# A change to a kernel

A Trainium2 kernel in raw Bass. Each change is traced through the code before it is run; then its result is given, and at the end why.

## The inputs

From the reference program:

~~~python
D_MODEL = 1024
BATCH = 1
SEQ = 128
DEPTH = 2
DEC_BATCH = 1
DEC_SEQ = 256
PAST_LEN = 128
GRID_W = 64
N_HEAD_A = 4
HD_A = 64
DV_A = 2 * HD_A
WIDTH_A = N_HEAD_A * DV_A
N_HEAD_B = 4
DK_B = 128
DV_B = 128
WIDTH_B = N_HEAD_B * DV_B
N_HEAD_C = 8
N_KV_C = 2
HD_C = 64
WIDTH_C = N_HEAD_C * HD_C
N_BRANCH = 3
D_FF = 2816
CHUNK = 64
Q_BLOCK = 128
ROPE_THETA = 10000.0
EPS = 1e-6
COL_SIZES = (
    N_HEAD_A * 2 * HD_A, N_HEAD_A * 2 * HD_A, WIDTH_A,
    N_HEAD_B * DK_B, WIDTH_B, N_HEAD_B * DK_B, N_HEAD_B * DK_B, WIDTH_B,
    WIDTH_C, N_KV_C * HD_C, N_KV_C * HD_C,
    N_BRANCH * D_MODEL,
)
COL_SPLITS = tuple(int(s) for s in np.cumsum(COL_SIZES)[:-1])
D_IN = int(sum(COL_SIZES))
kernel_name = 'hybrid_diffusion_prefix_trunk_step'
_drawn_inputs = setup_inputs
def setup_inputs(seed: int = 0) -> dict:
    key = jax.random.key(seed)
    ks = jax.random.split(key, 32)
    nrm = jax.random.normal
    f32 = jnp.float32
    d = D_MODEL
    return {
        'x_prompt': nrm(ks[0], (BATCH, SEQ, d), f32),
        'x_sample': nrm(ks[1], (DEC_BATCH, DEC_SEQ, d), f32),
        'c': nrm(ks[2], (DEC_BATCH, d), f32),
        'cache_a_k': nrm(ks[3], (DEC_BATCH, DEPTH, PAST_LEN, N_HEAD_A, 2 * HD_A), f32),
        'cache_a_v': nrm(ks[4], (DEC_BATCH, DEPTH, PAST_LEN, N_HEAD_A, DV_A), f32),
        'state_hgrn': nrm(ks[5], (DEC_BATCH, DEPTH, 2, N_HEAD_B, DK_B, DV_B), f32),
        'cache_c_k': nrm(ks[6], (DEC_BATCH, DEPTH, PAST_LEN, N_KV_C, HD_C), f32),
        'cache_c_v': nrm(ks[7], (DEC_BATCH, DEPTH, PAST_LEN, N_KV_C, HD_C), f32),
        'c_ctx': nrm(ks[8], (d,), f32),
        'ada_w': nrm(ks[9], (DEPTH, d, 9 * d), f32) * d ** -0.5,
        'ada_b': 0.02 * nrm(ks[10], (DEPTH, 9 * d), f32),
        'norm_pre': 1.0 + 0.05 * nrm(ks[11], (DEPTH, 3, d), f32),
        'norm_post': 1.0 + 0.05 * nrm(ks[12], (DEPTH, 3, d), f32),
        'ffn_gate': nrm(ks[13], (DEPTH, 2, d, D_FF), f32) * d ** -0.5,
        'ffn_up': nrm(ks[14], (DEPTH, 2, d, D_FF), f32) * d ** -0.5,
        'ffn_down': nrm(ks[15], (DEPTH, 2, D_FF, d), f32) * D_FF ** -0.5,
        'w_in': nrm(ks[16], (DEPTH, d, D_IN), f32) * d ** -0.5,
        'diff_lambda': 0.1 * nrm(ks[17], (DEPTH, 4, HD_A), f32),
        'diff_subln': 1.0 + 0.05 * nrm(ks[18], (DEPTH, DV_A), f32),
        'hgrn_lb': 0.5 * nrm(ks[19], (2, DEPTH, N_HEAD_B * DK_B), f32),
        'hgrn_gnorm': 1.0 + 0.05 * nrm(ks[20], (DEPTH, DV_B), f32),
        'gqa_qnorm': 1.0 + 0.05 * nrm(ks[21], (DEPTH, HD_C), f32),
        'gqa_knorm': 1.0 + 0.05 * nrm(ks[22], (DEPTH, HD_C), f32),
        'w_branch_a': nrm(ks[23], (DEPTH, WIDTH_A, d), f32) * WIDTH_A ** -0.5,
        'w_branch_b': nrm(ks[24], (DEPTH, WIDTH_B, d), f32) * WIDTH_B ** -0.5,
        'w_branch_c': nrm(ks[25], (DEPTH, WIDTH_C, d), f32) * WIDTH_C ** -0.5,
        'w_out': nrm(ks[26], (DEPTH, d, d), f32) * d ** -0.5,
    }
def setup_inputs(seed=0):
    import zlib
    import numpy as np
    out = dict(_drawn_inputs(seed))
    spreads = {}
    factors = {'state_hgrn': 8.0, 'gqa_qnorm': 8.0}
    for name, (base, spread) in spreads.items():
        noise = np.random.default_rng([zlib.crc32(name.encode()), seed]).standard_normal(out[name].shape)
        drawn = base * np.exp(spread * noise) if base else spread * noise
        out[name] = __import__('jax').numpy.asarray(drawn.astype(out[name].dtype))
    for name, factor in factors.items():
        out[name] = (out[name] * factor).astype(out[name].dtype)
    return out
~~~

## The kernel

This version passes the check below. Parts that the changes do not touch are left out, as marked.

~~~python
from collections import namedtuple
from contextlib import ExitStack
import math
import numpy as np
import concourse.bass as bass
from concourse import mybir
D, SEQ, LAT, DEPTH, PAST = 1024, 128, 256, 2, 128
T = SEQ + LAT
NB = T // 128
KT = D // 128
FF = 2816
FT = FF // 128
HA, HB, HC, KVC = 4, 4, 8, 2
GRID_W = 64
EPS = 1e-6
THETA = 10000.0
# ... lines 17 to 30 stand in the diff
        self.n = {}
    def start(self, key, value):
        self.n[key] = value
    def next(self, key, count=1):
        self.n[key] = self.n.get(key, 0) + count
        return self.n[key]
    def value(self, key, back=0):
        return self.n.get(key, 0) - back
def build(nc, io, out):
# ... lines 40 to 44 left out
    def at(name, shape, dt, offset):
        size = (int(np.prod(shape[1:])) * (1 if dt == u8 else 4) + 31) // 32 * 32
        return nc.alloc_sbuf_tensor_at(name, shape, dt, offset=offset), offset + size
    x, o = at("x", [128, KT, T], f32, base)
    hold, _ = at("hold", [128, 6, 1024], f32, o)
    h_hi, o = at("h_hi", [128, KT, T], f32r, o)
    h_lo, o = at("h_lo", [128, KT, T], f32r, o)
    raw, o = at("raw", [128, RAW, 1024], f32, o)
    w_hi, o = at("w_hi", [128, SPLIT, 1024], f32r, o)
    w_lo, o = at("w_lo", [128, SPLIT, 1024], f32r, o)
    R = o
    act_hi, o = at("act_hi", [128, FT, T], f32r, R)
    act_lo, R_END = at("act_lo", [128, FT, T], f32r, o)
    x_out, _ = at("x_out", [128, NB, D], f32, R)
    proj, r = at("proj", [128, P_TILES, T], f32, R)
    s_in, r = at("s_in", [128, 2, HB, 128], f32, r)
    s_mid, r = at("s_mid", [128, 2, HB, 128], f32, r)
# ... lines 62 to 67 stand in the diff
    gates = in_proj("gates", AQ, 4, f32)
    gate_b = in_proj("gate_b", AK, 8, f32)
    S_IN = R + P_TILES * T * 4
# ... lines 71 to 80 left out
    hold_sq, _ = at("hold_sq", [128, 3, 1024], f32, o - KT * T * 4)
    silu, o = at("silu", [128, 2, T], f32, o)
    prod, o = at("prod", [128, 2, T], f32, o)
    Y_END = Y + 36864
# ... lines 85 to 91 stand in the diff
    first_w, o = at("first_w", [128, 16, 1024], f32, R)
    lam_in, o = at("lam_in", [128, DEPTH, 4, 64], f32, o)
    lam_p, o = at("lam_p", [128, DEPTH * 2, 64], f32, o)
    mask_f, o = at("mask_f", [128, 2, len(LEVELS), 64], f32, o)
    assert o <= R_END
# ... lines 97 to 135 left out
    k_sum, _ = at("k_sum", [128, HB * T], f32, W1)
    scan_b, _ = at("scan_b", [128, HB * T], f32, S_IN)
# ... lines 138 to 149 left out
    con, o = at("con", [128, C_N], f32, o)
# ... lines 151 to 155 left out
    mod, o = at("mod", [128, MOD_TILES, 2], f32, o)
    tick, o = at("tick", [128, 1], f32, o)
    tick_a, o = at("tick_a", [128, 1], f32, o)
    c_col, o = at("c_col", [128, KT, 32], f32, o)
# ... lines 160 to 179 left out
    head_ones, swap = con[:, C_HEAD:C_HEAD + 128], con[:, C_SWAP:C_SWAP + 128]
    with ExitStack() as ctx:
        def pb(name, shape):
            return ctx.enter_context(nc.psum_tensor(name, shape, f32))
        X = [pb("X0", [128, 2, 512]), pb("X1", [128, 2, 512])]
# ... lines 185 to 190 stand in the diff
        hi_ready = [sem(f"hi_ready{s}") for s in range(SPLIT)]
        lo_ready = [sem(f"lo_ready{s}") for s in range(SPLIT)]
        first_in = [sem(f"first_in{n}") for n in range(16)]
        unit_done = [sem(f"unit_done{s}") for s in range(SPLIT)]
        x_free = [sem("x0_free"), sem("x1_free")]
# ... lines 196 to 202 stand in the diff
                 "c_sq_ready c_sum_ready c_root_ready c_norm_done dup_ready dup_copied "
# ... lines 204 to 206 left out
        S = {n: sem(n) for n in names}
# ... lines 208 to 212 left out
        def weight(w, L, r0, nk, col, width, f=None):
            v = w[ds(L, 1), r0:r0 + nk * 128, ds(col, width)] if f is None else \
                w[ds(L, 1), f, r0:r0 + nk * 128, ds(col, width)]
            return v.rearrange("l (k p) c -> p (l k) c", p=128)
        def halves(L, w, col, dest, rhs, tag, tiles=KT, f=None):
# ... lines 218 to 226 stand in the diff
            return Unit("w", 4, 256, weight(io[f"w_branch_{'abc'[b]}"], L, 0, 4, i * 256, 256), 0, 0, True, True, ("br", b),
                        (f"y{'abc'[b]}", i), 0, 0, 0, 0, 0)
        def between(units, riders, first=0, rest=0):
            out_, n, r = units[:first], len(units) - first - rest, len(riders)
            for j, u in enumerate(units[first:]):
                out_.append(u)
                out_ += riders[j * r // n:(j + 1) * r // n]
            return out_
        def paired(units):
            return [units[0], units[2], units[1], units[3], *units[4:]]
        def up_units(L, f):
            u = []
            for i in range(11):
                u += halves(L, "ffn_gate", i * 256, 0, "h", ("gate", i), f=f) + halves(L, "ffn_up", i * 256, 1, "h", ("up", i), f=f)
            return u
        def down_units(L, f):
            u = []
            for j in range(4):
                u += halves(L, "ffn_down", j * 256, j % 2, "act", ("y", j), FT, f)
            return u
# ... lines 247 to 264 left out
            return u
# ... lines 266 to 285 stand in the diff
        for name, units in PHASES.items():
            for j, u in enumerate(units):
                if u.kind == "w":
                    u = u._replace(n=len(W), split=len(W) % SPLIT, split_turn=len(W) // SPLIT)
                else:
                    u = u._replace(n=len(ALL) - len(W), raw=-1)
                if name[1] in ("fill", "merge"):
                    u = u._replace(dest=tiles)
                    for m in range(u.width // 128):
                        TILE_OF[name[0], u.tag[0], u.tag[1] * (u.width // 128) + m] = tiles + m
                        bank = (tiles + m) % 2 if name[1] == "fill" and j < AFTER_C else (tiles + m) % 4
                        BANK.append(bank)
                        TURN.append(turns[bank])
                        turns[bank] += 1
                    tiles += u.width // 128
                units[j] = u
                ALL.append((name, j))
# ... lines 303 to 352 stand in the diff
        @block.sync
        def _(sp):
            seen = Seen()
# ... lines 356 to 362 stand in the diff
                        if before.kind == "w":
                            sp.wait_ge(lo_ready[before.split], before.split_turn + 1)
                        else:
                            sp.wait_ge(S["ada_used"], before.n + 1)
                    sp.dma_start(raw_of(u).rearrange("p (k c) -> p k c", c=u.width), u.src).then_inc(loaded[u.raw], 16)
            sp.dma_start(con[:, 0:C_DUP], io["consts"][:, 0:C_DUP]).then_inc(S["const_in"], 16)
            sp.dma_start(rows[0:V_ROWS, 0:DEPTH, :], io["vec_rows"].rearrange("l r c -> r l c")).then_inc(S["rows_in"], 16)
            for name, r0, n, c0, w in (("c_ctx", M_CTX, KT, 0, 128), ("c", M_C, KT, 0, 128), ("hgrn_lb", M_LB, 16, 0, 128),
# ... lines 371 to 373 left out
                sp.dma_start(rows[r0:r0 + n, 2, c0:c0 + w], io[name]).then_inc(S["rows_in"], 16)
            sp.dma_start(x_rows[:, 0, :], io["x_prompt"][0]).then_inc(S["x_in"], 16)
            sp.dma_start(x_rows[:, 1:3, :], io["x_sample"][0].rearrange("(b p) c -> p b c", p=128)).then_inc(S["xs_in"], 16)
            for n, u in enumerate(PHASES["first"]):
                if n == 12:
                    stream(0, 2)
                sp.dma_start(raw_of(u).rearrange("p (k c) -> p k c", c=u.width), u.src).then_inc(first_in[u.n], 16)
            stream(2, RAW)
            sp.dma_start(con[:, C_DUP:], io["consts"][:, C_DUP:]).then_inc(S["table_in"], 16)
            sp.dma_start(lam_in[:, :, :, :], io["diff_lambda"].partition_broadcast(128)).then_inc(S["lam_in_s"], 16)
            sp.dma_start(mask_f[:, :, :, :], io["masks"]).then_inc(S["mask_in"], 16)
# ... lines 385 to 389 left out
        def _(pool):
# ... lines 391 to 430 left out
        def _(pe):
# ... lines 432 to 446 left out
            def gemm(u):
                pe.wait_ge(lo_ready[u.split], u.split_turn + 1)
                for m in range(u.width // 128):
# ... lines 450 to 453 left out
                    if m == 0 and u.width == 256:
                        mm.then_inc(S["half_done"], 1)
# ... lines 456 to 464 left out
            def ada_unit(u):
                if u.raw < 0:
# ... lines 467 to 511 stand in the diff
                    n += 1
                    pe.wait_ge(lo_ready[u.split], u.split_turn + 1)
                    if u.first:
                        pe.wait_ge(x_free[u.dest], seen.next(("xf", u.dest)))
# ... lines 516 to 522 stand in the diff
                        pe.wait_ge(lo_ready[u.split], u.split_turn + 1)
                        if u.first:
                            pe.wait_ge(x_free[u.dest], seen.next(("xf", u.dest)))
                    for m in range(2):
                        mm = product(X[u.dest][:, m, 0:T], u, m, u.k0, k == 0, k == KT - 1, (k % 4,))
# ... lines 528 to 532 left out
                    part(head[1], k)
# ... lines 534 to 550 stand in the diff
                nc.tensor.matmul(S5[:, 0:T], ones, y_sum[:, :], start=True, stop=False)
# ... lines 552 to 554 left out
            def x_sums(units):
                for k in range(KT):
# ... lines 557 to 563 stand in the diff
                for h in range(4):
# ... lines 565 to 577 left out
            def attention(kind):
# ... lines 579 to 595 left out
                def turn(n):
# ... lines 597 to 635 left out
            def recurrence():
                evicted("p", CQ - 1)
                turn_tokens(BI, [(0, X[0][:, 0, :]), (1, X[0][:, 1, :]), (2, X[1][:, 0, :])]).then_inc(S["nat_ready"], 1)
                pe.wait_ge(S["out_taken"], seen.value("out_taken"))
# ... lines 640 to 663 left out
                pe.wait_ge(S["lev_taken"], seen.value("lev_taken"))
# ... lines 665 to 692 left out
            def pairs_of_act():
                last = seen.next("act_ready", 11)
                return ("act_ready", *[min(last, last - 11 + 2 * n + 2) for n in range(6)])
# ... lines 696 to 702 stand in the diff
                pe.wait_ge(S["ctx_in"], seen.next("ctx_in", 32))
                for h in range(HA):
                    mm = nc.tensor.transpose(S6[:, h * 128:h * 128 + 128], ctx_k[:, h * 128:h * 128 + 128], ident)
# ... lines 706 to 731 left out
                nc.tensor.transpose(S6[:, 0:128], ctx_ck[:, :], ident).then_inc(S["nat_ready"], 1)
# ... lines 733 to 758 left out
            for b in range(NB):
# ... lines 760 to 763 left out
                for k in range(KT):
                    bank = (S7, S5)[k // 4][:, :] if b == 2 else X[b][:, k // 4, :]
                    mm = nc.tensor.transpose(bank[:, k % 4 * 128:k % 4 * 128 + 128],
                                             x_rows[:, b, k * 128:k * 128 + 128], ident)
# ... lines 768 to 785 stand in the diff
                stream(PHASES[L, "down1"], pairs_of_act())
                if L + 1 < DEPTH:
                    moving = gap(PHASES[L, "gap2"])
            y_sums()
            banks = [(X[0][:, 0, :], X[0][:, 1, :]), (X[1][:, 0, :], X[1][:, 1, :]), (Ab[:, :], S7[:, :])]
            for c in range(4):
                pe.wait_ge(S["x_ready"], KT + 3 * KT * DEPTH - KT + 2 * c + 2)
# ... lines 793 to 799 left out
        def _(act):
            seen = Seen()
            A = nc.scalar.activation
            def highs(upto):
                for u in W[seen.value("high"):min(upto, len(W))]:
                    seen.next("high")
                    act.wait_ge(loaded[u.raw], 16 * (u.raw_turn + 1))
                    if u.split_turn:
                        act.wait_ge(unit_done[u.split], u.split_turn)
                    A(slot(w_hi, u), raw_of(u), ACT.Copy).then_inc(hi_ready[u.split], 1)
# ... lines 810 to 826 left out
            def gate_out(u):
# ... lines 828 to 834 left out
                if kind == "gc" and m >= 4:
                    act.wait_ge(S["gate_free"], 8 * L + m - 3)
                dst, m4 = (gate_b, m) if kind == "gb" else (gates, m % 4)
                A(dst[:, m4, :], G[BANK[g]][:, 0:T], ACT.Copy).then_inc(g_free[BANK[g]], 1)
                if m % 4 == 3:
                    act.wait_ge(g_free[BANK[g]], TURN[g] + 1)
                    four = dst[:, m4 - 3:m4 + 1, :]
                    A(four, four, ACT.Sigmoid).then_inc(S["gate_ready"], 1)
# ... lines 843 to 845 left out
            def inverse_root(parts, scale, dst, src):
                for out_, sums in parts:
                    ins = A(out_, sums, ACT.Ln, bias=eps[:, 0:1], scale=scale)
                ins.then_inc(S["act_step"], 1)
                act.wait_ge(S["act_step"], seen.next("act_step"))
                return A(dst, src, ACT.Exp, scale=-0.5)
# ... lines 852 to 882 stand in the diff
                A(tick_a[:, :], eps[:, :], ACT.Silu)
            def x_squares(k0, k1):
                for k in range(k0, k1):
                    act.wait_ge(S["x_ready"], seen.next("x_ready"))
                    A(sq[:, k, :], x[:, k, :], ACT.Square).then_inc(S["x_sq_ready"], 1)
# ... lines 888 to 896 left out
            def y_square(u):
                n = seen.next("y_pairs")
                if n > 1:
                    act.wait_ge(S["y_added"], n - 1 - (n - 1) // 4)
                    act.wait_ge(S["sum_ready"], seen.value("sum_ready"))
                A(prod[:, :, :], X[u.dest][:, :, 0:T], ACT.Square).then_inc(S["y_sq_ready"], 1)
# ... lines 903 to 921 left out
            def attention(kind):
# ... lines 923 to 929 left out
                def copy(n):
# ... lines 931 to 935 left out
                    A(pT[:, 0:cs, 0:w], X[n % 2][:, 0:cs, 0:w], ACT.Copy).then_inc(S["turned_copied"], 1)
# ... lines 937 to 946 left out
            def mixer_loads(L):
                act.dma_start(ctx_k[:, :], io["cache_a_k"][ds(L, 1)].rearrange("l t c -> t (l c)")).then_inc(S["ctx_in"], 16)
                act.dma_start(ctx_v[:, :], io["cache_a_v"][ds(L, 1)].rearrange("l t c -> t (l c)")).then_inc(S["ctx_in"], 16)
            def mixer(L):
# ... lines 951 to 964 left out
                act.dma_start(ctx_cv[:, :], io["cache_c_v"][ds(L, 1)].rearrange("l t c -> t (l c)")).then_inc(S["ctx_c_in"], 16)
# ... lines 966 to 974 left out
                A(c_kd[:, :, :], X[1][:, :, :], ACT.Copy).then_inc(S["dup_copied"], 1)
# ... lines 976 to 984 left out
                A(br[2][0][:, :, :], proj[:, CQ:CQ + 4, :], ACT.Copy).then_inc(S["br_hi_ready"], 1)
# ... lines 986 to 1020 left out
                A(br[1][0][:, :, :], proj[:, BQ:BQ + 4, :], ACT.Copy).then_inc(S["br_hi_ready"], 1)
                fill(3)
                for u in PHASES[L, "merge"]:
                    for m in (2 * u.tag[1], 2 * u.tag[1] + 1):
                        act.wait_ge(S["sum_made"], 8 * L + m + 1)
                        A(mg[m][0][:, m % 4, :], gate_b[:, m, :], ACT.Copy).then_inc(S["mg_hi_ready"], 1)
# ... lines 1027 to 1029 left out
            A(c_col[:, :, 0:2].rearrange("p k g -> p g k"), misc[:, 0:16].rearrange("p (g k) -> p g k", g=2), ACT.Silu) \
                .then_inc(S["c_ready"], 1)
            A(lb[:, 1, :, :], lb_d[:, :, :], ACT.Sigmoid)
# ... lines 1033 to 1045 stand in the diff
            h_highs(2, KT)
            silu_table()
            for L in range(DEPTH):
                stream(PHASES[L, "up0"], {"gate": gate_silu})
                if L == 0:
                    act.wait_ge(S["lam_ready"], 1)
                    A(lam_s[:, :, :], lam_s[:, :, :], ACT.Exp).then_inc(S["c_ready"], 1)
                root_table()
                stream(PHASES[L, "down0"], {"y": y_square})
                gap(PHASES[L, "gap0"])
                mixer_loads(L)
                stream(PHASES[L, "proj"], {})
                mixer(L)
                root_table()
                stream(PHASES[L, "out"], {"y": y_square})
                gap(PHASES[L, "gap1"])
                silu_table()
                stream(PHASES[L, "up1"], {"gate": gate_silu})
                root_table()
                stream(PHASES[L, "down1"], {"y": y_square})
                if L + 1 < DEPTH:
                    gap(PHASES[L, "gap2"])
                    silu_table()
            root_of_sums()
            for n in (0, 1, 2, 4):
                b, a = n % NB, n // NB
                act.wait_ge(S["y_turned"], n + 1)
                A(x_out[:, b, a * 512:a * 512 + 512], ((X[0], X[1])[b][:, a, :] if b < 2 else (Ab, S7)[a][:, :]), ACT.Copy) \
# ... lines 1074 to 1079 left out
        def _(dve):
# ... lines 1081 to 1085 left out
            def step(ins):
                ins.then_inc(S["dve_step"], 1)
# ... lines 1088 to 1122 stand in the diff
                else:
                    dve.wait_ge(unit_done[u.split], u.split_turn + 1)
            def fill(count):
                for u in PHASES[L, "fill"][seen.next("fill", count) - count - 58 * L:][:count]:
                    kind, i = u.tag
                    if kind == "p":
                        tile_wait(u, 0)
                        V.tensor_scalar(proj[:, i, :], G[BANK[u.dest]][:, 0:T], 1.0, None, MUL).then_inc(g_free[BANK[u.dest]], 1)
                    if kind in ("ya", "yc"):
                        if i % 2 == 0:
                            dve.wait_ge(S["gate_ready"], 6 * L + i // 2 + 1 + 2 * (kind == "yc"))
                        for m in range(2):
# ... lines 1135 to 1139 left out
                            else:
# ... lines 1141 to 1143 left out
                                V.tensor_tensor(acc(t), acc(t), gates[:, t % 4, :], ADD).then_inc(S["gate_free"], 1)
            def merge():
                def low(t):
                    dve.wait_ge(S["mg_hi_ready"], 8 * L + t + 1)
                    V.tensor_tensor(mg[t][1][:, t % 4, :], gate_b[:, t, :], mg[t][0][:, t % 4, :], SUB).then_inc(S["mg_ready"], 1)
                dve.wait_ge(S["gate_ready"], 6 * L + 6)
                dve.wait_ge(S["gate_free"], 8 * L + 8)
                for u in PHASES[L, "merge"]:
                    for m in range(2):
# ... lines 1153 to 1157 left out
                        V.tensor_tensor(gate_b[:, t, :], gate_b[:, t, :], acc(t), ADD).then_inc(S["sum_made"], 1)
# ... lines 1159 to 1166 left out
            def shifts(L, n):
                dve.wait_ge(S["mod_taken"], MOD_READY[L, 3 * n])
                m0 = 3 * n * KT
                step(V.tensor_tensor(mB[:, :, :], mod[:, m0:m0 + KT, :], layer_vec(L, m0), ADD))
            def scales(L, n):
                dve.wait_ge(S["mod_taken"], MOD_READY[L, 3 * n + 1])
                m0 = (3 * n + 1) * KT
# ... lines 1174 to 1176 left out
            def marked(ins):
                ins.then_inc(S["dve_step"], 1)
                return seen.next("dve_step")
            GROUPS = list(enumerate(((0, SEQ), (SEQ, T))))
            def first_pre():
                dve.wait_ge(S["root_ready"], seen.next("root_ready"))
                step(V.reciprocal(root[:, :], root[:, :]))
# ... lines 1184 to 1198 stand in the diff
                dve.wait_ge(S["norm_ready"], seen.next("my_norm", KT))
# ... lines 1200 to 1207 left out
            def pre():
# ... lines 1209 to 1213 left out
                def times_root(k):
                    dve.wait_ge(S["dve_step"], made[k])
# ... lines 1216 to 1229 left out
            def post_factors(L, n):
                dve.wait_ge(S["mod_taken"], MOD_READY[L, 3 * n + 2])
                m0 = (3 * n + 2) * KT
# ... lines 1233 to 1243 left out
                        V.tensor_tensor(x[:, t, :], x[:, t, :], y[:, t, :], ADD).then_inc(S["x_ready"], 2)
                    else:
                        for k in (2 * c, 2 * c + 1):
                            V.tensor_tensor(x[:, k, :], x[:, k, :], y[:, k, :], ADD).then_inc(S["x_ready"], 1)
# ... lines 1248 to 1255 left out
            def y_out():
                def go(u, i):
# ... lines 1258 to 1262 left out
                    ins.then_inc(x_free[u.dest], 1)
                    dve.wait_ge(x_free[u.dest], seen.next(("mine", u.dest)))
# ... lines 1265 to 1366 left out
            def recurrence():
# ... lines 1368 to 1383 left out
                def products(n):
# ... lines 1385 to 1389 left out
                    first, second = (k, q) if d == 0 else (q, k)
# ... lines 1391 to 1457 left out
            def mixer(L):
# ... lines 1459 to 1465 left out
                V.tensor_copy(ctx_kT[:, :, :].rearrange("p h c -> p (h c)"), S6[:, :]).then_inc(S["nat_copied"], 1)
# ... lines 1467 to 1506 left out
            V.memset(c_col[:, :, :], 0.0).then_inc(S["c_zero"], 1)
# ... lines 1508 to 1523 left out
                    V.tensor_copy(xb[:, 1], S5[:, :].rearrange("p (k t) -> p k t", k=4)).then_inc(S["x_ready"], KT)
# ... lines 1525 to 1530 left out
            def factors(L, n):
                def early():
                    if (L, n) != (DEPTH - 1, 2):
# ... lines 1534 to 1547 stand in the diff
                    dve.wait_ge(S["mask_in"], 16)
                    V.tensor_copy(masks[:, :, :, :], mask_f[:, :, :, :])
                stream(PHASES[L, "up0"], {"up": up_out})
                post_factors(L, 0)
# ... lines 1552 to 1558 stand in the diff
                    step(V.tensor_tensor(neg_lam[:, :], neg_lam[:, :], con[:, C_LAM:C_LAM + DEPTH], SUB))
# ... lines 1560 to 1562 left out
                post_factors(L, 1)
# ... lines 1564 to 1570 stand in the diff
                post()
            for n in (3, 5):
                b = n % NB
                dve.wait_ge(S["y_turned"], n + 1)
                V.tensor_copy(x_out[:, b, 512:], X[0][:, 1, :] if b == 0 else S7[:, :]).then_inc(S["rows_out_ready"], 1)
def constants():
    con = np.zeros((128, C_N), np.float32)
# ... lines 1578 to 1592 left out
    con[:, C_COS:C_COS + LAT] = np.cos(ang)
    con[:, C_SIN:C_SIN + LAT] = np.sin(ang)
# ... lines 1595 to 1602 stand in the diff
        second = i % par >= par // 2
# ... lines 1604 to 1620 left out
def kernel(**inputs):
# ... lines 1622 to 1631 left out
    io = {n: nc.dram_tensor(f"in_{n}", a.shape, mybir.dt.from_np(a.dtype), kind="ExternalInput").ap()
# ... lines 1633 to 1637 left out
~~~

## The check

Each version is built for the chip and then run in the instruction-level simulator with its race detector on. The run must end, and the outputs must be finite and agree with the reference within bounds. A version can fail by a data race, a semaphore race, a deadlock, NaN or inf, wrong values, a read of memory that it has not written, or a refusal by the build. The simulator fills memory that was never written with NaN and refuses most reads of bytes that still belong to an earlier tile.

## Change 1, to the kernel above

~~~diff
--- before.py
+++ after.py
@@ -17,14 +17,14 @@
 MODS = 9
 MOD_TILES = MODS * KT
 LAM_INIT = [0.8 - 0.6 * math.exp(-0.3 * l) for l in range(DEPTH)]
-RAW, SPLIT, HOLD = 4, 4, 9
+RAW, SPLIT, HOLD, GAP = 4, 4, 18, 24
 AQ, AK, AV, BQ, BI, BFF, BFB, BG, CQ, CK, CV = 0, 4, 8, 12, 16, 20, 24, 28, 32, 36, 37
 P_TILES = 38
 GATE_COL = P_TILES * 128
 LEVELS = [128, 64, 32, 16, 8, 4, 2]
 V_PRE, V_POST, V_ROWS = MOD_TILES, MOD_TILES + 3 * KT, MOD_TILES + 6 * KT
 M_CTX, M_C, M_LB, M_SUB, M_GN, M_QN, M_KN, M_ROWS = 0, 8, 16, 32, 34, 36, 38, 40
-C_ID, C_ONE, C_HEAD, C_SWAP, C_LAM, C_SEL, C_DUP, C_COS, C_SIN, C_N = 0, 128, 256, 384, 512, 516, 520, 776, 1032, 1288
+C_ID, C_ONE, C_HEAD, C_SWAP, C_LAM, C_DUP, C_COS, C_SIN, C_N = 0, 128, 256, 384, 512, 516, 772, 1028, 1284
 Unit = namedtuple("Unit", "kind nk width src dest k0 first last rhs tag n raw raw_turn split split_turn")
 class Seen:
     def __init__(self):
@@ -62,6 +62,10 @@
     assert r <= R_END
     acc_e, r = at("acc_e", [128, 6, T], f32, r)
     R_END = max(R_END, r)
+    hold_c, r = at("hold_c", [128, 2, 1024], f32, R + 2 * FT * T * 4)
+    assert r <= R_END
+    hold_b, _ = at("hold_b", [128, 3, 1024], f32, R + FT * T * 4)
+    hold_a, _ = at("hold_a", [128, 4, 1024], f32, R + 4 * T * 4)
     def in_proj(name, tile, tiles, dt):
         return at(name, [128, tiles, T], dt, R + tile * T * 4)[0]
     acc_c = in_proj("acc_c", CK, 2, f32)
@@ -85,7 +89,7 @@
     assert o <= Y_END
     y_sum, o = at("y_sum", [128, T], f32, o)
     root, o = at("root", [128, T], f32, o)
-    ada_row, o = at("ada_row", [128, 512], f32, o)
+    ada_t, o = at("ada_t", [128, 256], f32, o)
     assert o <= Y_END
     rows, o = at("rows", [128, 3, 128], f32, Y)
     x_rows, o = at("x_rows", [128, NB, D], f32, o)
@@ -185,6 +189,7 @@
         Ab = pb("Ab", [128, 512])
         S5, S6, S7 = pb("S5", [128, 512]), pb("S6", [128, 512]), pb("S7", [128, 512])
         G = [Ab, S7, S5, S6]
+        MOD = [Ab, S7, S6]
         def sem(name):
             return ctx.enter_context(nc.semaphore(name))
         loaded = [sem(f"loaded{s}") for s in range(RAW + HOLD)]
@@ -196,7 +201,7 @@
         g_free = [sem(f"g{b}_free") for b in range(4)]
         names = ("const_in table_in mask_in rows_in lam_in_s lam_ready x_in xs_in rows_turned vec_ready c_ready c_zero x_turned x_copied x_ready "
                  "x_sq_ready y_sq_ready y_added sum_ready root_ready norm_ready hh_ready h_ready silu_ready act_ready "
-                 "dve_step act_step half_done gate_ready gate_free sum_made mg_hi_ready ada_used ada_copied mod_turned mod_taken "
+                 "dve_step act_step half_done gate_ready gate_free sum_made mg_hi_ready ada_used ada_copied mod_taken "
                  "proj_ready ctx_in nat_ready nat_copied nat_out swap_ready rope_done scores_ready max_ready "
                  "probs_ready comb_ready turned_ready turned_copied out_ready out_taken "
                  "o_sq_ready o_sum_ready o_root_ready br_ready br_hi_ready split_ready "
@@ -218,9 +223,8 @@
             return [Unit("w", min(4, tiles - k0), 256, weight(io[w], L, k0 * 128, min(4, tiles - k0), col, 256, f), dest, k0,
                          k0 == 0, k0 + 4 >= tiles, rhs, tag, 0, 0, 0, 0, 0) for k0 in range(0, tiles, 4)]
         def ada(L, m0, m1):
-            return [Unit("ada", 4, 256, weight(io["ada_w"], L, k0 * 128, 4, g * 512 + j * 256, 256), j, k0, j + k0 == 0,
-                         j == 1 and k0 == 4, "c", g, 0, 0, 0, 0, 0)
-                    for g in range(2 * m0, 2 * m1) for j in range(2) for k0 in (0, 4)]
+            return [Unit("ada", 1, 1024, weight(io["ada_w"], L, k * 128, 1, m * 1024, 1024), 0, k, k == 0, k == KT - 1, "c", m,
+                         0, 0, 0, 0, 0) for m in range(m0, m1) for k in range(KT)]
         def tile(L, col, tag):
             return Unit("w", KT, 128, weight(io["w_in"], L, 0, KT, col, 128), 0, 0, True, True, "h", tag, 0, 0, 0, 0, 0)
         def branch(L, b, i):
@@ -266,20 +270,19 @@
         AFTER_C = 32
         PHASES, W = {"first": ada(0, 1, 2) + ada(0, 0, 1)}, []
         for L in range(DEPTH):
-            riders = ada(L, 2, 6) if L == 0 else ada(L, 2, 6)[16:]
-            PHASES[L, "up0"] = between(paired(up_units(L, 0)), riders[:24], SPLIT)
-            PHASES[L, "down0"] = between(down_units(L, 0), riders[24:], 0, 6)
-            PHASES[L, "gap0"] = ada(L, 6, 8)
+            riders = ada(L, 2, 5) if L == 0 else []
+            PHASES[L, "up0"] = between(paired(up_units(L, 0)), riders[:16], SPLIT)
+            PHASES[L, "down0"] = between(down_units(L, 0), riders[16:], 0, 6)
+            PHASES[L, "gap0"] = ada(L, 5, 8)
             PHASES[L, "proj"] = paired(proj_units(L))
             PHASES[L, "fill"] = fill_units(L)
             PHASES[L, "merge"] = merge_units(L)
             PHASES[L, "out"] = out_units(L)
-            riders = ada(L, 8, 9) + (ada(L + 1, 0, 2) if L + 1 < DEPTH else [])
-            PHASES[L, "gap1"] = riders[:16]
-            PHASES[L, "up1"] = between(paired(up_units(L, 1)), riders[16:], SPLIT)
+            PHASES[L, "gap1"] = ada(L, 8, 9) + (ada(L + 1, 0, 2) if L + 1 < DEPTH else [])
+            PHASES[L, "up1"] = paired(up_units(L, 1))
             PHASES[L, "down1"] = down_units(L, 1)
             if L + 1 < DEPTH:
-                PHASES[L, "gap2"] = ada(L + 1, 2, 5)[:16]
+                PHASES[L, "gap2"] = ada(L + 1, 2, 5)
         ALL, TILE_OF, tiles = [], {}, 0
         BANK, TURN, turns = [], [], [0] * 4
         ALL = []
@@ -303,50 +306,66 @@
                 if u.kind == "w":
                     W.append(u)
         ALL = [(name, j) for name, j in ALL if name != "first"]
-        READER, BEHIND = {}, {}
+        PLACE = [*range(14), *range(18, 22)]
+        READERS, BEHIND = {}, {}
         for name, units in PHASES.items():
-            if name[1][:3] == "gap":
-                last = [u for u in PHASES[name[0], {"gap0": "up0", "gap1": "fill", "gap2": "up1"}[name[1]]] if u.kind == "w"][-1]
-                for j in range(min(HOLD, len(units))):
-                    BEHIND[last.n + (4 if name[1] == "gap1" else 8) + j] = (name, j)
-                READER[name] = last
+            if name[1][:3] != "gap":
+                continue
+            L, n = name[0], {"gap0": 0, "gap1": 1, "gap2": 2}[name[1]]
+            last = [u for u in PHASES[L, ("up0", "fill", "up1")[n]] if u.kind == "w"][-1]
+            y_units = [u for u in PHASES[L, ("down0", "out", "down1")[n]] if u.kind == "w"]
+            if n == 1:
+                READERS[name] = [last] * 9 + [y_units[1]] * 9
+                behind = [last.n + 4 + j for j in range(9)] + [last.n + 14 + j // 3 for j in range(9)]
+            else:
+                READERS[name] = [last] * 11 + [y_units[18 + i] for i in (1, 1, 1, 1, 2, 2, 3)]
+                behind = [last.n + 8 + j for j in range(11)]
+            for j, at_ in zip(PLACE, behind):
+                if j < len(units):
+                    BEHIND.setdefault(at_, []).append((name, j))
+            if len(units) == GAP:
+                BEHIND.setdefault(y_units[-1].n + SPLIT, []).extend(
+                    (name, j) for j in ((14, 15, 16, 17, 22, 23) if n == 1 else
+                                        (11, 12, 13, 18, 14, 19, 20, 15, 21, 16, 17, 22, 23)))
         order, late = [], []
         for name, j in ALL:
             u = PHASES[name][j]
             if u.kind == "ada":
-                if name not in READER or j >= HOLD:
+                if name not in READERS:
                     late.append((SPLIT, name, j))
                 continue
             order.append((name, j))
             late = [(n - 1, *v) for n, *v in late]
             order += [(a, b) for n, a, b in late if n == 0]
             late = [v for v in late if v[0]]
-            if u.n in BEHIND:
-                order.append(BEHIND[u.n])
-        assert not late
+            order += BEHIND.get(u.n, [])
+        assert not late and len(order) == len(ALL)
         ALL, RING = order, []
         for g, (name, j) in enumerate(ALL):
-            if name in READER and j < HOLD:
-                turn = list(READER).index(name)
-                ALL[g] = PHASES[name][j] = PHASES[name][j]._replace(raw=RAW + j, raw_turn=turn)
+            if name in READERS and j in PLACE:
+                turn = list(READERS).index(name)
+                ALL[g] = PHASES[name][j] = PHASES[name][j]._replace(raw=RAW + PLACE.index(j), raw_turn=turn)
             else:
                 n = len(RING)
                 ALL[g] = PHASES[name][j] = PHASES[name][j]._replace(raw=n % RAW, raw_turn=n // RAW)
                 RING.append(ALL[g])
-        READER = list(READER.values())
+        READERS = list(READERS.values())
         W = [u for units in PHASES.values() for u in units if u.kind == "w"]
         MOD_READY, groups = {}, 0
         for u in [u for units in PHASES.values() for u in units if u.kind == "ada" and u.last]:
             groups += 1
-            MOD_READY[sum(m == u.tag // 2 for _, m in MOD_READY) if u.tag % 2 == 0 else
-                      sum(m == u.tag // 2 for _, m in MOD_READY) - 1, u.tag // 2] = groups
+            MOD_READY[sum(m == u.tag for _, m in MOD_READY), u.tag] = groups
         END = {name: max([u.n + 1 for u in units if u.kind == "w"], default=0) for name, units in PHASES.items()}
         PRELUDE, LEVEL_FILL = 2, [(n + 1) * 14 // len(ITEMS) - n * 14 // len(ITEMS) for n in range(len(ITEMS))]
         def raw_of(u):
             if u.raw < 0:
                 return first_w[:, u.n, :]
             if u.raw >= RAW:
-                return hold_sq[:, u.raw - RAW, :] if u.raw < RAW + 3 else hold[:, u.raw - RAW - 3, :]
+                n = u.raw - RAW
+                for place, size in ((hold_sq, 3), (hold, 6), (hold_c, 2), (hold_b, 3), (hold_a, 4)):
+                    if n < size:
+                        return place[:, n, :]
+                    n -= size
             return raw[:, u.raw, 0:u.nk * u.width]
         def slot(t, u):
             return t[:, u.split, 0:u.nk * u.width]
@@ -356,7 +375,7 @@
             def stream(n0, n1):
                 for u in ALL[n0:n1]:
                     if u.raw >= RAW:
-                        reader = READER[u.raw_turn]
+                        reader = READERS[u.raw_turn][u.raw - RAW]
                         sp.wait_ge(unit_done[reader.split], reader.split_turn + 1)
                     elif u.raw_turn:
                         before = RING[u.raw_turn * RAW + u.raw - RAW]
@@ -467,45 +486,27 @@
                     pe.wait_ge(first_in[u.n], 16)
                 else:
                     pe.wait_ge(loaded[u.raw], 16 * (u.raw_turn + 1))
-                g = u.n // 4
-                if u.first and g >= 2:
-                    pe.wait_ge(S["ada_copied"], g - 1)
-                w = raw_of(u).rearrange("p (k c) -> p k c", c=256)
-                for k in range(4):
-                    mm = nc.tensor.matmul(G[g % 2][32 * k:32 * k + 32, u.dest * 256:u.dest * 256 + 256], c_col[:, u.k0 + k, :],
-                                          w[:, k, :], start=u.k0 == 0, stop=u.k0 == 4, tile_position=(0, 32 * k))
+                g = u.n // KT
+                if u.first and g >= 3:
+                    pe.wait_ge(S["ada_copied"], g - 2)
+                w = raw_of(u).rearrange("p (t q c) -> p q t c", q=4, c=32)
+                for q in range(4):
+                    mm = nc.tensor.matmul(MOD[g % 3][32 * q:32 * q + 32, 0:256].rearrange("p (t c) -> p t c", c=32),
+                                          c_col[:, u.k0, :], w[:, q, :, :], start=u.first, stop=u.last, tile_position=(0, 32 * q))
                 mm.then_inc(S["ada_used"], 1)
-            def ada_turn(u):
-                g = u.n // 4
-                seen.next("turn")
-                pe.wait_ge(S["ada_copied"], g + 1)
-                if g:
-                    pe.wait_ge(S["mod_taken"], g)
-                for m in range(4):
-                    mm = nc.tensor.matmul(S6[:, 2 * m:2 * m + 2], ada_row[:, m * 128:m * 128 + 128], con[:, C_SEL:C_SEL + 2],
-                                          start=True, stop=True)
-                mm.then_inc(S["mod_turned"], 1)
-            pending = []
-            def turn_pending():
-                if pending:
-                    ada_turn(pending.pop())
-            def ada_step(u):
-                ada_unit(u)
-                turn_pending()
                 if u.last:
-                    pending.append(u)
+                    seen.next("group")
             def stream(units, moving=None):
                 units = list(units)
                 if callable(moving):
                     head = [u for u in units if u.kind == "w"][:4]
                     moving(head)
-                    turn_pending()
                     units = [u for u in units if u not in head]
                     moving = None
                 n = 0
                 for u in units:
                     if u.kind == "ada":
-                        ada_step(u)
+                        ada_unit(u)
                         continue
                     if moving and n < len(moving) - 1:
                         pe.wait_ge(S[moving[0]], moving[1 + n])
@@ -516,7 +517,6 @@
                     for m in range(2):
                         mm = product(X[u.dest][:, m, 0:T], u, m, u.k0, u.first, u.last)
                     mm.then_inc(unit_done[u.split], 1)
-                    turn_pending()
             def by_tiles(head):
                 def part(u, k):
                     if k % 4 == 0:
@@ -534,17 +534,15 @@
                 for k in range(4, KT):
                     pe.wait_ge(S["h_ready"], seen.next("h_ready"))
                     part(head[2], k)
-                turn_pending()
                 for k in range(4, KT):
                     part(head[3], k)
             def gap(units):
                 y_sums()
-                for u in units[:8]:
-                    ada_step(u)
+                for u in units[:len(units) // 2]:
+                    ada_unit(u)
                 x_sums([])
-                turn_pending()
-                for u in units[8:]:
-                    ada_step(u)
+                for u in units[len(units) // 2:]:
+                    ada_unit(u)
                 return by_tiles
             def y_sums():
                 pe.wait_ge(S["y_added"], seen.next("y_added", 3))
@@ -557,7 +555,7 @@
                     pe.wait_ge(S["x_sq_ready"], seen.next("x_sq_ready"))
                     mm = nc.tensor.matmul(S5[:, 0:T], ones, sq[:, k, :], start=k == 0, stop=k == KT - 1)
                     if k % 2 and k // 2 < len(units):
-                        ada_step(units[k // 2])
+                        ada_unit(units[k // 2])
                 mm.then_inc(S["sum_ready"], 1)
             def head_sums():
                 pe.wait_ge(S["o_sq_ready"], seen.next("o_sq_ready"))
@@ -696,7 +694,7 @@
             def mixer():
                 pe.wait_ge(S["proj_ready"], seen.next("proj_ready", 6))
                 pe.wait_ge(S["table_in"], 16)
-                pe.wait_ge(S["mod_taken"], seen.value("turn"))
+                pe.wait_ge(S["ada_copied"], seen.value("group"))
                 turn_tokens(AV, [(0, X[0][:, 0, :]), (1, X[0][:, 1, :])]).then_inc(S["nat_ready"], 1)
                 turn_tokens(AV, [(2, X[1][:, 0, :])])
                 turn_tokens(AK, [(0, X[1][:, 1, :])]).then_inc(S["nat_ready"], 1)
@@ -768,18 +766,15 @@
                 mm.then_inc(S["x_turned"], 1)
             pe.wait_ge(S["c_ready"], 1)
             for u in PHASES["first"][:4]:
-                ada_step(u)
+                ada_unit(u)
             x_sums(PHASES["first"][4:7])
             for u in PHASES["first"][7:]:
-                ada_step(u)
-            turn_pending()
+                ada_unit(u)
             moving = by_tiles
             for L in range(DEPTH):
                 stream(PHASES[L, "up0"], moving)
                 stream(PHASES[L, "down0"], pairs_of_act())
-                turn_pending()
                 stream(PHASES[L, "proj"], gap(PHASES[L, "gap0"]))
-                turn_pending()
                 mixer()
                 stream(PHASES[L, "out"], ("mg_ready", 8 * L + 4, 8 * L + 8))
                 stream(PHASES[L, "up1"], gap(PHASES[L, "gap1"]))
@@ -852,31 +847,13 @@
             def root_of_sums():
                 act.wait_ge(S["sum_ready"], seen.next("sum_ready"))
                 A(root[:, :], S5[:, 0:T], ACT.Sqrt, bias=eps[:, 0:1], scale=1.0 / D).then_inc(S["root_ready"], 1)
-            def ada_rows(u):
-                g = u.n // 4
-                act.wait_ge(S["ada_used"], u.n + 1)
-                act.wait_ge(S["mod_turned"], g)
-                A(ada_row[:, :], G[g % 2][:, :], ACT.Copy).then_inc(S["ada_copied"], 1)
-            def ada_take(u):
-                act.wait_ge(S["mod_turned"], u.n // 4 + 1)
-                A(mod[:, 4 * u.tag:4 * u.tag + 4, :].rearrange("p m g -> p (m g)"), S6[:, 0:8], ACT.Copy) \
-                    .then_inc(S["mod_taken"], 1)
             def gap(units):
                 root_of_sums()
-                groups = [u for u in units if u.last]
-                ada_rows(groups[0])
-                x_squares(0, 2)
-                ada_take(groups[0])
-                ada_rows(groups[1])
-                x_squares(2, KT)
+                act.wait_ge(S["ada_used"], units[2].n + 1)
+                x_squares(0, KT)
                 root_of_sums()
-                ada_take(groups[1])
-                if len(groups) == 4:
-                    ada_rows(groups[2])
+                act.wait_ge(S["ada_used"], units[:9][-1].n + 1)
                 h_highs(0, KT)
-                if len(groups) == 4:
-                    ada_take(groups[2])
-                    ada_rows(groups[3])
             def root_table():
                 A(tick_a[:, :], eps[:, :], ACT.Sqrt)
             def silu_table():
@@ -1033,13 +1010,7 @@
             A(omlb[:, 1, :, :], lb_d[:, :, :], ACT.Sigmoid, scale=-1.0)
             A(tick_a[:, :], eps[:, :], ACT.Sqrt)
             x_squares(0, KT)
-            first = [u for u in PHASES["first"] if u.last]
-            ada_rows(first[0])
-            ada_take(first[0])
             root_of_sums()
-            for u in first[1:3]:
-                ada_rows(u)
-                ada_take(u)
             highs(2)
             h_highs(0, 2)
             highs(SPLIT)
@@ -1088,35 +1059,25 @@
                 dve.wait_ge(S["dve_step"], seen.next("dve_step"))
             def wide(v, n):
                 return v.unsqueeze(1).broadcast_to([128, n, v.shape[-1]])
-            def ada_rows(u):
+            def ada_take(u):
+                g = u.n // KT
                 dve.wait_ge(S["ada_used"], u.n + 1)
-                dve.wait_ge(S["mod_turned"], u.n // 4)
-                V.tensor_copy(ada_row[:, :], G[u.n // 4 % 2][:, :]).then_inc(S["ada_copied"], 1)
-            def ada_take(u):
-                dve.wait_ge(S["mod_turned"], u.n // 4 + 1)
-                V.tensor_copy(mod[:, 4 * u.tag:4 * u.tag + 4, :].rearrange("p m g -> p (m g)"), S6[:, 0:8]) \
+                V.transpose(ada_t[:, :], MOD[g % 3][:, 0:256]).then_inc(S["ada_copied"], 1)
+                dve.wait_ge(S["ada_copied"], g + 1)
+                V.tensor_copy(mod[:, KT * u.tag:KT * u.tag + KT, :], ada_t[:, :].rearrange("p (t c) -> p t c", c=32)[:, :, 0:2]) \
                     .then_inc(S["mod_taken"], 1)
-                dve.wait_ge(S["mod_taken"], u.n // 4 + 1)
+                dve.wait_ge(S["mod_taken"], g + 1)
             def stream(units, outputs, early=None):
-                turn = None
                 for u in units:
                     if u.kind == "ada":
                         if u.last:
-                            if turn:
-                                ada_take(turn)
-                            ada_rows(u)
-                            turn = u
+                            ada_take(u)
                         continue
                     if u.last and u.tag[0] in outputs:
                         dve.wait_ge(unit_done[u.split], u.split_turn + 1)
                         outputs[u.tag[0]](u, u.tag[1])
-                    if turn:
-                        ada_take(turn)
-                        turn = None
                     if early and u.first and u.tag == ("y", 3):
                         early()
-                if turn:
-                    ada_take(turn)
             def tile_wait(u, m):
                 if m == 0 and u.width == 256:
                     dve.wait_ge(S["half_done"], seen.next("half_done"))
@@ -1184,15 +1145,15 @@
                 for c in range(4):
                     t = slice(2 * c, 2 * c + 2)
                     made = marked(V.tensor_tensor(sq[:, t, :], x[:, t, :], wide(root[:, :], 2), MUL))
+                first = [u for u in PHASES["first"] if u.last]
+                ada_take(first[0])
                 scales(0, 0)
                 dve.wait_ge(S["dve_step"], made)
                 for k in range(KT):
                     for g, (t0, t1) in GROUPS:
                         ins = V.tensor_scalar(sq[:, k, t0:t1], sq[:, k, t0:t1], mA[:, k, g:g + 1], None, MUL)
                 made = marked(ins)
-                last = [u for u in PHASES["first"] if u.last][-1]
-                ada_rows(last)
-                ada_take(last)
+                ada_take(first[1])
                 dve.wait_ge(S["dve_step"], made)
                 shifts(0, 0)
                 dve.sem_inc(S["norm_ready"], KT)
@@ -1534,14 +1495,14 @@
                         shifts(L + n // 2, (n + 1) % 3)
                         scales(L + n // 2, (n + 1) % 3)
                 return early
-            def last_group(units):
-                groups = [u for u in units if u.last]
-                if len(groups) == 4:
-                    ada_take(groups[3])
+            def take_groups(units):
+                for u in units:
+                    if u.last:
+                        ada_take(u)
             for L in range(DEPTH):
                 if L:
                     pre()
-                    last_group(PHASES[L - 1, "gap2"])
+                    take_groups(PHASES[L - 1, "gap2"])
                 else:
                     first_pre()
                     layer_lambda()
@@ -1552,7 +1513,7 @@
                 stream(PHASES[L, "down0"], {"y": y_out()}, factors(L, 0))
                 post()
                 pre()
-                last_group(PHASES[L, "gap0"])
+                take_groups(PHASES[L, "gap0"])
                 if L == 0:
                     dve.wait_ge(S["c_ready"], 2)
                     step(V.tensor_tensor(neg_lam[:, :], lam_s[:, :, 1], lam_s[:, :, 0], SUB))
@@ -1564,7 +1525,7 @@
                 stream(PHASES[L, "out"], {"y": y_out()}, factors(L, 1))
                 post()
                 pre()
-                last_group(PHASES[L, "gap1"])
+                take_groups(PHASES[L, "gap1"])
                 stream(PHASES[L, "up1"], {"up": up_out})
                 post_factors(L, 2)
                 stream(PHASES[L, "down1"], {"y": y_out()}, factors(L, 2))
@@ -1595,8 +1556,6 @@
     for l in range(DEPTH):
         con[:, C_LAM + l] = LAM_INIT[l]
         con[:, C_LAM + DEPTH + l] = 1.0 - LAM_INIT[l]
-    for g in range(2):
-        con[:, C_SEL + g] = i % 32 == g
     masks = np.zeros((128, 2, len(LEVELS), 128), np.float32)
     for n, par in enumerate(LEVELS):
         same = i[:, None] // par == i[None, :] // par
~~~

### Trace

1. Hunks in order.
- Constants: HOLD 9 to 18, GAP 24, C_SEL removed, so C_DUP onwards moves down by 4.
- New SBUF aliases hold_c, hold_b, hold_a inside region R; ada_row becomes ada_t [128,256].
- MOD = [Ab, S7, S6]; semaphore mod_turned removed.
- ada(): eight units of one k-tile by 1024 columns per mod index m.
- Phases: riders move; gaps hold 24 units (8 in the last gap1).
- PLACE, READERS, BEHIND and raw_of: 18 held slots and a new load order.
- sync: per-slot reader.
- PE: ada_unit accumulates in MOD, no turn step; gap splits its units in half; mixer waits ada_copied.
- ACT: ada_rows and ada_take removed, gap waits ada_used.
- DVE: ada_take by V.transpose; first_pre, stream and take_groups take the groups.

2. Does the new arithmetic land each column in its place? `w[:, q, :, :]` selects columns t*128+32q+c. The matmul puts c_col's column g' on partition 32q+g', PSUM column 32t+c. A 32x32 block transpose gives ada_t[32q+c, 32t+g'], and `[:, :, 0:2]` copies it to mod[:, 8m+t, g]. Partition p=32q+c is column 128t+p: correct. Shapes [128,8,2] match.

3. Are the operands legal? K=128, M=32, N=256, output 1 KiB in one bank, column tile 32q equal to the start partition. Start is set on k=0 only. The Trainium skill's PSUM page says such a start clears its bank only on the quadrants it writes, so four quadrant groups sharing a bank do not clear each other. The transpose reads 4-byte PSUM on VectorE into SBUF, in 32x32 blocks. All 128 partitions and 256 columns were written, c_col being zero-filled, so NaN has no source here.

4. Group numbers: first 0,1 (m=1,0); up0 2,3; down0 4; gap0 5-7; gap1 8-10; gap2 11-13; layer 1 gap0 14-16, gap1 17. Can a bank be overwritten before it is read? Group g follows g-3, and `ada_copied >= g-2` means groups 0..g-3 are copied. g=3 needs 1, g=7 needs 5, g=17 needs 15. By gap0 five copies are done, so even g=7 does not wait for the gap's own takes.

5. Other users of S6, Ab, S7: group 1 enters S7 after x_sums has waited for all eight squares, hence after the x copies. The mixer waits `ada_copied >= seen.value("group")`, 8 in layer 0 and 17 in layer 1, and DVE takes gap0 before its mixer. In gap1, the out units have waited mg_ready 8L+8, after every merge eviction. No bank conflict appears.

6. Can DVE wait on a mod_taken that only it will raise later? scales(0,0) needs 1, after ada_take(first[0]); shifts(0,0) needs 2, after first[1]. post_factors(0,0) needs m=2, count 3, taken in up0. early() at ("y",3) needs m=4, count 5: between() over 18 of the 24 down units places the eighth rider after unit 17, before unit 18, so it is taken first. m=5,6,7 come from gap0, m=8 from gap1, layer 1's m=0,1 from gap1 and m=2..4 from gap2. Each take precedes its use. MOD_READY's occurrence count picks the right layer.

7. ada_t and mod hazards: the transpose is followed by `wait ada_copied >= g+1`, the copy by `wait mod_taken >= g+1`. The next transpose therefore follows the previous read.

8. Space: proj 58368 bytes, s_in and s_mid 4096 each, so acc_e runs from R+66560 to R+75776. hold_c starts at 2*33792=67584 and ends at 75776, exactly R_END: the assert holds. ada_t and con do not grow.

9. Does hold_c overwrite start-up data? lam_p is R+67584..68608 and mask_f ends at 72192, both inside it. The first load waits for up0's last unit. layer_lambda and the mask copy precede DVE's up0 outputs, and PE must have seen x_free from those outputs: ordered.

10. gap0 and gap2 over act: hold_b is act_lo tiles 0-7, readers y_units[19] (tiles 4-7), which follows y_units[18]. hold_a begins at act_hi tile 4; its slots end in tiles 6, 9, 11, 14, and the readers are units 1, 2, 2, 3 of the last column, covering tiles through 7, 11, 11, 15. All covered. proj is written only from products that follow the gap on PE.

11. gap1: the nine new slots wait y_units[1] of out, whose moving wait is mg_ready 8L+8. That ends the merge reads of gate_b and acc. Later out units still read mg, and mg's placement is in left-out lines; whether hold_a or hold_b overlaps it cannot be seen. ctx_k's placement is also left out.

12. Load order: gap0 lists 11 plus 13 units, gap1 18 plus 6, each 24; the last gap1 has 8 units in slots 0..7. So len(order)==len(ALL). Slot turns 0..4 match 16*(raw_turn+1), since slots 0..7 are loaded in all five gaps and the rest in the first four.

13. Deadlock? In gap0, SP after proj unit 3 issues j=14, waiting proj0's lo_ready; j=22 waits for j=14 used. PE runs 14..17 before 22, and SP issues held j=18..21 without needing them to be consumed. Waits on y_units[19..21] concern units whose weights are already loaded. In gap1, waits at last.n+14 concern a unit about eight earlier. Ring units after the next four weight units rely on conversion running SPLIT ahead; ACT's stream body is left out, but the old late list used the same distance of SPLIT.

14. ACT's removed waits: the new `ada_used` for units[2] frees hold_sq (3 slots) before x_squares. units[8] frees hold (j 3..8, exactly h_hi and h_lo, 24576 bytes) before h_highs. For the eight-unit gap, units[:9][-1] is the last unit. PE issues units[2] before x_sums and does not wait for h_highs within the gap, so no cycle forms.

15. Weighing: every printed hazard closes. The riskiest new access is the DMA into hold_a and hold_b, closed for down by the per-slot y_units readers and for merge by mg_ready before out unit 1; mg's unseen placement is the remaining doubt. If a fault exists, a race there would be met first. The forecast is a pass.

Verdict before the run: it passes the check (chance of passing: 75 in 100).

### Result

The version passed the check. It also gave the right result on a Trainium2 chip.

## Why change 1 passed

A near version failed with a data race:

~~~text
RaceCondition: Single-core race (core 0)
WRITE(sq_108) without proper synchronization with prior op READ(hold_sq_109) which is PE instruction #1783, but this WRITE is only synchronized with PE instructions through #1782.
Prior Instruction I-4777 :  PE Matmult wait:S[ada_copied]>=3 out=[dt.float32@S6_set:[[512, 32], [1, 256]]] in=[dt.float32@hold_sq_109_set:[[3072, 128], [128, 8], [1, 32]], dt.float32@c_col_166_set:[[256, 128], [1, 32]]] start_tensor_calc=True stop_tensor_calc=False tile_size=(128, 32) tile_position=(0, 0) 
[cut]
~~~

From that version to this one:

~~~diff
--- before.py
+++ after.py
@@ -316,6 +316,6 @@
             y_units = [u for u in PHASES[L, ("down0", "out", "down1")[n]] if u.kind == "w"]
             if n == 1:
-                READERS[name] = [last] * 9 + [y_units[3]] * 9
-                behind = [last.n + 4 + j for j in range(9)] + [last.n + 16 + j for j in range(9)]
+                READERS[name] = [last] * 9 + [y_units[1]] * 9
+                behind = [last.n + 4 + j for j in range(9)] + [last.n + 14 + j // 3 for j in range(9)]
             else:
                 READERS[name] = [last] * 11 + [y_units[18 + i] for i in (1, 1, 1, 1, 2, 2, 3)]
@@ -848,8 +848,10 @@
                 act.wait_ge(S["sum_ready"], seen.next("sum_ready"))
                 A(root[:, :], S5[:, 0:T], ACT.Sqrt, bias=eps[:, 0:1], scale=1.0 / D).then_inc(S["root_ready"], 1)
-            def gap():
+            def gap(units):
                 root_of_sums()
+                act.wait_ge(S["ada_used"], units[2].n + 1)
                 x_squares(0, KT)
                 root_of_sums()
+                act.wait_ge(S["ada_used"], units[:9][-1].n + 1)
                 h_highs(0, KT)
             def root_table():
@@ -1022,5 +1024,5 @@
                 root_table()
                 stream(PHASES[L, "down0"], {"y": y_square})
-                gap()
+                gap(PHASES[L, "gap0"])
                 mixer_loads(L)
                 stream(PHASES[L, "proj"], {})
@@ -1028,5 +1030,5 @@
                 root_table()
                 stream(PHASES[L, "out"], {"y": y_square})
-                gap()
+                gap(PHASES[L, "gap1"])
                 silu_table()
                 stream(PHASES[L, "up1"], {"gate": gate_silu})
@@ -1034,5 +1036,5 @@
                 stream(PHASES[L, "down1"], {"y": y_square})
                 if L + 1 < DEPTH:
-                    gap()
+                    gap(PHASES[L, "gap2"])
                     silu_table()
             root_of_sums()
~~~

The easiest place to break is the aliasing of `hold_sq` with `sq`, and of `hold` with `h_hi` and `h_lo`. Gap weights wait there while PE reads them; ACT then overwrites `sq` with `x_squares` and `h_hi` with `h_highs`, and DVE overwrites `h_lo` after that. The old gap got its order from `ada_rows(groups[0])`, `ada_rows(groups[1])` and, with four groups, `ada_rows(groups[2])`, whose `ada_used` waits came before those writes; `ada_rows(groups[3])` came after `h_highs`, but its units were not in held slots. Change 1 moves the takes to DVE, so those waits leave ACT.

The replacement lines are `act.wait_ge(S["ada_used"], units[2].n + 1)` before `x_squares(0, KT)` and `act.wait_ge(S["ada_used"], units[:9][-1].n + 1)` before `h_highs(0, KT)`. Slots 0 to 2 are `hold_sq` and slots 3 to 8 are `hold`. Both waits concern units that PE issues without needing ACT's following write, so no cycle forms.

The near version's `gap()` had neither wait. The other lines that differ change only the readers and load places of gap1, so they do not touch the pair in the message. Its message pairs a write of `sq_108` with PE's read of `hold_sq_109`. That matmul writes `S6`, waits `ada_copied>=3` and starts at tile position (0, 0). By `g - 2` and `MOD[g % 3]` it is group 5, the first unit of gap0 in layer 0. The synchronisation ends one PE instruction earlier, which fits the `sum_ready` wait in `root_of_sums`. The rule, overwriting only when synchronized through the last reader, comes from the code and the message. The unguarded `h_highs` in that version was not run as far as a report.

The trace in hindsight. The forecast was right. Step 14 decided it: it names both new `ada_used` waits, the slots each frees, and why no cycle forms. These are the lines the near version lacked. Step 15 names the DMA into `hold_a` and `hold_b` as the riskiest access instead; the shown failure was the ACT write to `sq`, which step 14 had already closed.

Recounted: groups 5 to 7 in gap0, 8 and 17 at the mixer, `hold_c` ending at 75776, the tile ends 6, 9, 11, 14, and 11 plus 13 loads in gap0.

Steps 11 and 13 rested on left-out lines: the placement of `mg` and `ctx_k`, and ACT's stream body. The pass settles those doubts for this version in the simulator, and the chip run gave the right result.

To carry over. When a change moves work from one engine to another, list the waits that leave with it, and for every buffer aliased with a load slot check that the engine overwriting it still waits for the last reader of each overlapping slot.
